# A change to a kernel

A Trainium2 kernel in raw Bass. Each change is traced through the code before it is run; then its result is given, and at the end why.

## The inputs

From the reference program:

~~~python
D_MODEL = 1024
BATCH = 1
SEQ = 512
DEPTH = 2
N_A_LAYERS = DEPTH // 2
N_B_LAYERS = DEPTH - N_A_LAYERS
CONV_WIDTH = 31
FOX_HEADS = 16
FOX_HEAD_DIM = D_MODEL // FOX_HEADS
MEM_LEN = 256
MEM_HEADS = 4
MEM_HEAD_DIM = D_MODEL // MEM_HEADS
D_FF = 4 * D_MODEL
Q_BLOCK = 128
RMS_EPS = 1e-6
LN_EPS = 1e-5
N_MIXERS = 2
N_HEADS = 16
HEAD_DIM = D_MODEL // N_HEADS
CONV_WIDTH_2 = 3
BRANCHES = ((128, 1), (512, 4), (2048, 16))
NUM_BUCKETS = 32
MAX_DISTANCE = 2048
D_FF_2 = ((8 * D_MODEL // 3 + 255) // 256) * 256
EPS = 1e-6
NEG_INF = -1e30
_drawn_inputs = setup_inputs
def setup_inputs(seed=0):
    out = dict(first_inputs(seed))
    for name, value in second_inputs(seed + 1).items():
        if name != "x":
            out[name + "_2"] = value
    return out
def setup_inputs(seed=0):
    import zlib
    import numpy as np
    out = dict(_drawn_inputs(seed))
    spreads = {}
    factors = {'norm_mem_g': 8.0,
     'norm_memsrc_g': 6.78,
     'conv_pw1_b': 4.607,
     'conv_ln_b': 5.295,
     'kv_norm_g': 3.771,
     'rel_bias_2': 3.053}
    for name, (base, spread) in spreads.items():
        noise = np.random.default_rng([zlib.crc32(name.encode()), seed]).standard_normal(out[name].shape)
        drawn = base * np.exp(spread * noise) if base else spread * noise
        out[name] = __import__('jax').numpy.asarray(drawn.astype(out[name].dtype))
    for name, factor in factors.items():
        out[name] = (out[name] * factor).astype(out[name].dtype)
    return out
~~~

## The kernel

This version passes the check below. Parts that the changes do not touch are left out, as marked.

~~~python
from contextlib import ExitStack, contextmanager
import numpy as np
import concourse.bass as bass
from concourse import mybir
P = 128
F32 = mybir.dt.float32
F32R = mybir.dt.float32r
ALU = mybir.AluOpType
ACT = mybir.ActivationFunctionType
AX_X = mybir.AxisListType.X
D = 1024
S = 512
DC = D // P
TB = S // P
MEM = 256
MB = MEM // P
D_FF = 4 * D
# ... lines 18 to 23 stand in the diff
BRANCHES = ((128, 1), (512, 4), (2048, 16))
RMS_EPS, LN_EPS = 1e-6, 1e-5
MASKED = -1e30
SLOTS = 4
COLS = 512
GCOLS = 640
SBUF_BASE = 16640
GROUP = {
# ... lines 32 to 47 stand in the diff
PROLOGUE = dict(pe_side=2 + DC, psum_read=4, step=3)
def prep_counts(first, n, split=True, squares=True):
    c = {}
    if split:
        c.update(part_hi=n, part_lo=n)
    if squares:
        c.update(squared=n, step=sum(1 if p == 0 else 2 for p in range(first, first + n)))
    return c
VECTORS = {}
def vector_rows():
    rows, at = [], 0
# ... lines 59 to 64 left out
        VECTORS[name] = at
# ... lines 66 to 85 left out
        self.eng, self.count, self.index, self.per, self.parity = eng, {}, None, {}, 0
    def at(self, name, more=0):
        v = max(self.count.get(name, 0) + more, 0)
        return v if self.index is None else v + self.index * self.per.get(name, 0)
# ... lines 90 to 94 left out
        before = dict(self.count)
# ... lines 96 to 106 left out
    return {**GROUP[kind], "tiles": tiles}
# ... lines 108 to 112 left out
def attention_counts(kind):
    n = MEM_HEADS if kind == "mem" else HEADS
    c = {k: TB * n for k in ("scored", "maxed", "expd", "summed")}
    c["normed"] = (TB - 1) * n
    c.update({k: n for k in ("normed_last", "turned", "turned_hi", "turned_lo", "weighed", "out_hi", "out_lo")})
    if kind != "mem":
        c.update(tables=n // 2, shifted=TB * n)
    if kind == "fox":
        c["masked"] = n
    return c
def schedule(b, e, upto):
    def do(step, counts, *args, **kw):
        if step in e:
            e[step](*args, **kw)
        b.add(**counts)
    def groups(kind, src, rhs, dst=None, first=False, tiles=4, g=0, n=1, c0=None, **kw):
        for i in range(n):
            do("group", group_counts(kind, tiles), kind, src, g + i, rhs, dst, first and i == 0, tiles,
               at=(g if c0 is None else c0) + i, **kw)
            b.parity ^= 1
    def normed(kind, src, rhs, dst=None, n=1, **kw):
        do("group", {**group_counts(kind, 4), **STATS}, kind, src, 0, rhs, dst, True, 4, at=0, stats=True, **kw)
        b.parity ^= 1
        groups(kind, src, rhs, dst, n=n - 1, g=1, **kw)
    def add(src, rhs, gain=None, tiles=4, fresh=True, bias=None, row0=0, split=True):
        for g in range(2):
            do("group", group_counts("add", tiles), "add", src, g, rhs, None, fresh and g == 0, tiles,
               at=g, bias=bias, row0=row0)
            b.parity ^= 1
# ... lines 142 to 157 stand in the diff
        rounds = D_FF // D
        per_round = {}
        for part in (group_counts("relu2", 4), group_counts("relu2", 4),
# ... lines 161 to 170 left out
    def swiglu(layer, next_gain, split=True):
        src, down = f"glu2{layer}", f"down2{layer}"
# ... lines 173 to 175 left out
        add(down, "mid", row0=D)
        rest = (D_FF2 - 2 * D) // 256
        groups("gate", src, "h", "mid", g=8, n=rest, c0=0)
# ... lines 179 to 196 stand in the diff
    mem_attention(0, gain("norm_ff_g"))
    if upto <= 2:
        return do("dump", {})
# ... lines 200 to 204 left out
    do("columns", COLUMNS)
    groups("proj", "fox_v", "h", "v", n=2, rows=TB)
    do("gates", GATES)
# ... lines 208 to 213 stand in the diff
    mem_attention(1, gain("norm_ff_g", 1))
    if upto <= 5:
        return do("dump", {})
# ... lines 217 to 230 left out
    groups("proj", "dil_k", "h", "k", n=2)
    do("columns", COLUMNS)
    groups("proj", "dil_v", "h", "v", n=2, rows=TB)
# ... lines 234 to 240 left out
def build(nc, A, out, upto=99):
    with ExitStack() as ctx:
        build_in(nc, A, out, ctx, upto)
def build_in(nc, A, out, ctx, upto):
    def sem(name):
        return ctx.enter_context(nc.semaphore(name))
    KB = 1024
# ... lines 248 to 252 left out
    def at(name, shape, dt, offset):
        return nc.alloc_sbuf_tensor_at(name, shape, dt, offset=offset)
    rows, n_rows = vector_rows()
    R_X, R_H, R_MID = region(16 * KB), region(32 * KB), region(32 * KB)
    R_ST, R_W = region(16 * KB), region(32 * KB)
    R_A0, R_A1, R_T = region(32 * KB), region(32 * KB), region(8 * KB)
# ... lines 259 to 267 left out
    rstd, acc = at("rstd", [P, S], F32, region(2 * KB)), at("acc", [P, S], F32, region(2 * KB))
    ident, ones = at("ident", [P, P], F32, region(512)), at("ones", [P, P], F32, region(512))
    mask = at("mask", [P, P], F32, region(512))
    vec = at("vec", [P, n_rows], F32, region((n_rows * 4 + 31) // 32 * 32))
    small = at("small", [P, 64], F32, region(256))
    xnat = at("xnat", [P, TB, D], F32, R_MID)
    vrow = at("vrow", [P, 4, P], F32, R_A0)
    g_tab = at("g_tab", [HEADS, GCOLS], F32, R_A0 + 2 * KB)
# ... lines 276 to 287 stand in the diff
    wf_hi, wf_lo = at("wf_hi", [P, DC, P], F32R, R_A0 + 4 * KB), at("wf_lo", [P, DC, P], F32R, R_A0 + 8 * KB)
    f_t = at("f_t", [HEADS, 4, S], F32, R_A0 + 16 * KB)
    WID = 1280
    prob = [at(f"prob{i}", [P, WID], F32, R_H + i * 5 * KB) for i in range(2)]
    pt_hi = [at(f"pt_hi{i}", [P, WID], F32R, R_H + (10 + 10 * i) * KB) for i in range(2)]
    pt_lo = [at(f"pt_lo{i}", [P, WID], F32R, R_H + (15 + 10 * i) * KB) for i in range(2)]
    operand = {"h": (h_hi, h_lo), "mid": (mid_hi, mid_lo), "q": (q_hi, q_lo), "k": (k_hi, k_lo),
               "hm": (hm_hi, hm_lo), "km": (km_hi, km_lo), "vm": (vm_hi, vm_lo), "v": (v_hi, v_lo)}
    ps = ctx.enter_context(nc.psum_tensor("ps", [P, 8, S], F32))
# ... lines 297 to 302 stand in the diff
    tile_loaded = [sem(f"tile_loaded{i}") for i in range(SLOTS)]
    tile_hi, tile_lo = sem("tile_hi"), sem("tile_lo")
    tiles_used = sem("tiles_used")
    psum_read = sem("psum_read")
    t_ready = sem("t_ready")
    gated = sem("gated")
    part_hi, part_lo = sem("part_hi"), sem("part_lo")
    squared = sem("squared")
    step = sem("step")
# ... lines 312 to 317 stand in the diff
    scored, shifted, maxed, expd = (sem(n) for n in ("scored", "shifted", "maxed", "expd"))
    masked, summed, turned = sem("masked"), sem("summed"), sem("turned")
    normed_p, normed_last = sem("normed"), sem("normed_last")
    turned_hi, turned_lo, weighed = sem("turned_hi"), sem("turned_lo"), sem("weighed")
    out_hi, out_lo = sem("out_hi"), sem("out_lo")
    def column(j):
        return vec[:, j:j + 1]
# ... lines 325 to 328 left out
    TILES = dry.count["tiles"]
    def loaded_at(b, ahead):
        n = b.count.get("tiles", 0) + ahead
        v = 32 * (n // SLOTS + 1)
        if b.index is not None:
            v = v + b.index * (32 // SLOTS * b.per["tiles"])
# ... lines 335 to 338 left out
        to = operand[dst][lo]
# ... lines 340 to 351 left out
    for name, first, n in rows:
# ... lines 353 to 355 left out
        done = 0
# ... lines 357 to 372 left out
        def pair(wa, wb, off_a=0, off_b=0):
# ... lines 374 to 386 left out
        for layer in range(2):
# ... lines 388 to 391 left out
        def group(kind, src, g, rhs, dst, fresh, tiles, row0=0, **_):
            nonlocal stage_at
            for j in range(tiles):
                slot, _v = loaded_at(b, j)
                stage_at = stage[:, slot]
                sp.wait_ge(tile_lo, b.at("tiles", j - SLOTS + 1))
                for to, frm in src_of[src](g, j, row0):
                    sp.dma_start(to, frm).then_inc(tile_loaded[slot], 16)
        stage_at = None
        schedule(b, dict(group=group), upto)
        sp.wait_ge(stored, 16)
    @block.gpsimd
    def _(pool):
# ... lines 405 to 413 left out
        def group(kind, src, g, rhs, dst, fresh, tiles, **_):
            for j in range(tiles):
                slot, _v = loaded_at(b, j)
# ... lines 417 to 423 stand in the diff
                if kind != "fox" or h >= heads:
                    return
                pool.wait_ge(table_in[h % 2], 16 * (b.count.get("tables", 0) + h // 2 + 1))
                if h >= 2:
                    pool.wait_ge(shifted, b.at("shifted", TB * (h - 1)))
                pool.tensor_tensor(t[:, 2 + h % 2, :].rearrange("p (i k) -> p i k", i=TB),
                                   t[:, h % 2, :].rearrange("p (i k) -> p i k", i=TB),
                                   mask[:, :].unsqueeze(1).broadcast_to([P, TB, P]), ALU.add).then_inc(masked, 1)
            pool.wait_ge(part_lo, b.at("part_lo"))
            diagonals(0)
            for h in range(heads):
                diagonals(h + 1)
                for i in range(TB - 1):
# ... lines 437 to 452 stand in the diff
                    pe.wait_ge(psum_read, b.at("psum_read"))
                    sums(4 - base)
                if fresh:
                    pe.wait_ge(part_lo, b.at("part_lo", j + 1 - tiles))
                slot, _v = loaded_at(b, j)
                pe.wait_ge(tile_lo, b.at("tiles", j + 1))
                for a in range(2):
                    k = 2 * j + a
                    for n in range(rows or 4):
                        c = slice(n * P, (n + 1) * P)
                        if rows:
                            passes = ((r_hi[:, k, c], w_hi[:, slot, a, :]), (r_hi[:, k, c], w_lo[:, slot, a, :]),
                                      (r_lo[:, k, c], w_hi[:, slot, a, :]))
                        else:
                            passes = ((w_hi[:, slot, a, c], r_hi[:, k, :]), (w_hi[:, slot, a, c], r_lo[:, k, :]),
                                      (w_lo[:, slot, a, c], r_hi[:, k, :]))
                        for m, (lhs, mov) in enumerate(passes):
                            last = pe.matmul(ps[:, base + n, 0:width], lhs, mov, start=k == 0 and m == 0,
                                             stop=k == 2 * tiles - 1 and m == 2)
                last.then_inc(tiles_used, 1)
            if stats:
                pe.wait_ge(act_side, b.at("act_side", 1))
        def prologue():
# ... lines 476 to 484 left out
            last.then_inc(pe_side, 1)
            pe.wait_ge(x_in, 16)
            for c in range(DC):
                if c < 2:
                    pe.wait_ge(step, c + 1)
                for i in range(TB):
# ... lines 491 to 511 stand in the diff
            pe.wait_ge(psum_read, b.at("psum_read", -2))
            pe.wait_ge(rstd_ready, b.at("rstd_ready"))
            for i in range(TB):
                last = pe.transpose(ps[:, bank, i * P:(i + 1) * P], rstd[:, i * P:(i + 1) * P], ident[:, :])
            last.then_inc(pe_side, 1)
            pe.wait_ge(step, b.at("step", 1))
        def gates():
# ... lines 519 to 527 left out
            last.then_inc(pe_side, 1)
            pe.wait_ge(step, b.at("step", 3))
        def final_norm(gain):
            pe.wait_ge(step, b.at("step"))
# ... lines 532 to 542 stand in the diff
                for i in range(TB):
                    if h and mem:
                        pe.wait_ge(expd, b.at("expd", TB * (h - 1) + i + 1))
# ... lines 546 to 590 left out
        def output():
            pe.wait_ge(step, b.at("step"))
            for n in range(2 * TB):
                for a in range(4):
# ... lines 595 to 602 stand in the diff
        def split_tiles(first, n):
            for m in range(first, first + n):
                if b.index is None and b.count.get("tiles", 0) + m >= TILES:
                    return
                slot, v = loaded_at(b, m)
                act.wait_ge(tile_loaded[slot], v)
                act.wait_ge(tiles_used, b.at("tiles", m - SLOTS + 1))
                act.activation(w_hi[:, slot], stage[:, slot], ACT.Copy).then_inc(tile_hi, 1)
        def root(bank, eps):
            act.activation(rstd[:, :], ps[:, bank, :], ACT.Sqrt, scale=1.0 / D, bias=eps_col(eps)).then_inc(act_side, 1)
        def eps_col(eps):
            return small[:, 40:41] if eps == RMS_EPS else small[:, 41:42]
        def group(kind, src, g, rhs, dst, fresh, tiles, at=0, stats=False, rows=None, width=S, **_):
            split_tiles(SLOTS, tiles - 1)
# ... lines 617 to 628 stand in the diff
                act.wait_ge(t_ready, b.at("t_ready", 1))
                act.activation(mid_hi[:, 2 * at:2 * at + 2, :], t[:, 2:4, :], ACT.Copy).then_inc(part_hi, 1)
            if kind in ("relu2", "bmul"):
                for a in range(2):
                    act.wait_ge(t_ready, b.at("t_ready", a + 1))
# ... lines 634 to 668 stand in the diff
                if not whole:
                    act.wait_ge(psum_read, b.at("psum_read", m + 1 - n))
# ... lines 671 to 674 left out
                if squares:
# ... lines 676 to 678 left out
                    act.activation(t[:, a:a + 2, :], x[:, 2 * p:2 * p + 2, :], ACT.Square).then_inc(squared, 1)
        def steps_after(first, m):
            return sum(1 if p == 0 else 2 for p in range(first, first + m))
        def prep_all(gain, squares=True):
            act.wait_ge(psum_read, b.at("psum_read"))
# ... lines 684 to 697 stand in the diff
                last.then_inc(gated, 1)
                act.wait_ge(gated, b.at("gated", p + 1))
                act.activation(mid_hi[:, 2 * p:2 * p + 2, :], conv[:, 2 * p:2 * p + 2, :], ACT.Copy).then_inc(part_hi, 1)
        def gates():
# ... lines 702 to 714 left out
        def final_norm(gain):
            act.wait_ge(pe_side, b.at("pe_side", 1))
            root(4 * b.parity, RMS_EPS)
        def gates_load():
# ... lines 719 to 725 stand in the diff
            wid = 2 * S if mem else WID
            def load_table(h):
                if mem or h >= heads:
                    return
                if kind == "fox":
                    src = bass.AP(negc_dram.tensor, h * S, [[0, P], [1, S]])
                else:
                    src = bass.AP(skew_dram.tensor, h * P * GCOLS + P - 1, [[GCOLS - 1, P], [1, S]])
# ... lines 734 to 768 left out
        def output():
            act.wait_ge(t_ready, b.at("t_ready", 2 * TB))
            act.dma_start(out[0].rearrange("(i p) d -> p i d", p=P), xnat[:, :, :]).then_inc(stored, 16)
        def dump():
# ... lines 773 to 780 stand in the diff
        b = Book(dve)
        rstd2 = rstd[:, :].unsqueeze(1).broadcast_to([P, 2, S])
        def lo_of(to, value, hi):
            return dve.tensor_tensor(to, value, hi.bitcast(F32), ALU.subtract)
# ... lines 785 to 789 left out
        def group(kind, src, g, rhs, dst, fresh, tiles, at=0, stats=False, rows=None, width=S, scale=None,
# ... lines 791 to 797 left out
            dve.wait_ge(tiles_used, b.at("tiles", tiles))
            for a in range(2):
                bank, here = ps[:, base + 2 * a:base + 2 * a + 2, :], t[:, 2 * a:2 * a + 2, :]
                if kind == "add":
                    cs = range(4 * at + 2 * a, 4 * at + 2 * a + 2)
# ... lines 803 to 817 left out
                elif scale:
                    last = dve.scalar_tensor_tensor(out=here, in0=bank, scalar=scale, in1=rstd2, op0=ALU.mult,
                                                    op1=ALU.mult)
# ... lines 821 to 835 stand in the diff
                dve.tensor_tensor(t[:, 2:4, :], t[:, 0:2, :], t[:, 2:4, :], ALU.mult).then_inc(t_ready, 1)
                dve.wait_ge(part_hi, b.at("part_hi", 1))
                cs = slice(2 * at, 2 * at + 2)
                lo_of(mid_lo[:, cs, :], t[:, 2:4, :], mid_hi[:, cs, :]).then_inc(part_lo, 1)
            if kind in ("relu2", "bmul"):
                for a in range(2):
                    here, cs = t[:, 2 * a:2 * a + 2, :], slice(4 * at + 2 * a, 4 * at + 2 * a + 2)
# ... lines 843 to 849 left out
                for a in range(2):
                    here, cs = t[:, 2 * a:2 * a + 2, :], slice(4 * at + 2 * a, 4 * at + 2 * a + 2)
# ... lines 852 to 873 left out
        def prologue():
            dve.memset(small[:, 40:41], RMS_EPS)
            dve.memset(small[:, 41:42], LN_EPS)
            dve.wait_ge(pe_side, 1)
            dve.tensor_copy(vec[:, :], ps[:, 0, 0:n_rows]).then_inc(step, 1)
            dve.wait_ge(pe_side, 2)
            dve.wait_ge(rows_in, ROWS_IN)
            dve.tensor_tensor(g_tab[:, :], flat(ps[0:HEADS, 1:3, :], GCOLS), g_log[:, :], ALU.add).then_inc(step, 1)
# ... lines 882 to 900 stand in the diff
        def take(p, a, done):
            if p == 0:
                dve.tensor_tensor(acc[:, :], t[:, a, :], t[:, a + 1, :], ALU.add).then_inc(step, 1)
                return done + 1
            dve.tensor_tensor(t[:, a, :], t[:, a, :], t[:, a + 1, :], ALU.add).then_inc(step, 1)
# ... lines 906 to 908 left out
        def prep(gain, first, n, split, squares=True, whole=False):
            done = 0
            for m in range(n):
# ... lines 912 to 914 left out
                if split:
# ... lines 916 to 919 left out
                    last.then_inc(part_lo, 1)
                if squares:
                    dve.wait_ge(squared, b.at("squared", m + 1))
                    done = take(p, 2 * (p % 2), done)
        def prep_all(gain, squares=True):
# ... lines 925 to 963 stand in the diff
            for p in range(4):
                c = conv[:, 2 * p:2 * p + 2, :]
                dve.tensor_tensor(c, c, rstd2, ALU.mult).then_inc(step, 1)
            for p in range(4):
                cs = slice(2 * p, 2 * p + 2)
                dve.wait_ge(part_hi, b.at("part_hi", p + 1))
                lo_of(mid_lo[:, cs, :], conv[:, cs, :], mid_hi[:, cs, :]).then_inc(part_lo, 1)
        def columns():
# ... lines 972 to 975 left out
        def gates():
# ... lines 977 to 992 left out
        def final_norm(gain):
            dve.wait_ge(act_side, b.at("act_side", 1))
            dve.reciprocal(rstd[:, :], rstd[:, :]).then_inc(rstd_ready, 1)
            dve.wait_ge(rstd_ready, b.at("rstd_ready", 1))
            dve.wait_ge(psum_read, b.at("psum_read"))
            for c in range(DC):
                last = dve.scalar_tensor_tensor(out=x[:, c, :], in0=x[:, c, :], scalar=column(gain + c),
# ... lines 1000 to 1006 stand in the diff
            wid = 2 * S if mem else WID
            def shift(h, i):
# ... lines 1009 to 1056 left out
                    out_parts(h - 2)
        def output():
            for n in range(2 * TB):
# ... lines 1060 to 1066 stand in the diff
          "conv_ln_b", "conv_pw2_w", "conv_pw2_b", "kv_norm_g", "kvf_w", "fgate_b", "fox_wq", "fox_wo",
          "final_norm_g", "mix_norm_2", "ffn_norm_2", "final_norm_2", "conv_w_in_2", "conv_kernel_2",
          "conv_w_out_2", "attn_w_qkv_2", "attn_w_out_2", "rel_bias_2", "ffn_w_gate_2", "ffn_w_up_2",
# ... lines 1070 to 1084 left out
~~~

## The check

Each version is built for the chip and then run in the instruction-level simulator with its race detector on. The run must end, and the outputs must be finite and agree with the reference within bounds. A version can fail by a data race, a semaphore race, a deadlock, NaN or inf, wrong values, a read of memory that it has not written, or a refusal by the build. The simulator fills memory that was never written with NaN and refuses most reads of bytes that still belong to an earlier tile. The race detector takes semaphore waits and drains, with what follows from them, as order. Queue order serves between TensorE's matmuls and transposes, except in the row-tile case below; on another engine it does not order a compute instruction's write after an earlier compute instruction's read, whatever the distance. It also counts as data races, when nothing orders them, two engines on one PSUM bank and 32-partition quadrant, reads included; two matmuls from different row tiles of one tiling mode into one bank and quadrant; and two Pool instructions in which different Q7 cores both read or both write the same 16 partitions, the cores being counted from each operand's start partition. A wait on an engine's compute instruction covers its earlier compute instructions. Most reads of SBUF or PSUM bytes last written under another tensor's name are refused, padding included.

## Change 1, to the kernel above

~~~diff
--- before.py
+++ after.py
@@ -18,6 +18,8 @@
 D_FF2 = 2816
 TAPS = 31
 PAD = TAPS - 1
+DVE_PAIRS = 3
+ROUNDS = [(0, 5), (5, 5), (10, 5), (15, 4), (19, 4), (23, 4), (27, 4)]
 HEADS, HEAD_DIM = 16, 64
 MEM_HEADS, MEM_HEAD_DIM = 4, 256
 BUCKETS, MAX_DISTANCE = 32, 2048
@@ -32,16 +34,18 @@
     "relu2": dict(psum_read=2, t_ready=2, part_hi=2, part_lo=2),
     "gate": dict(psum_read=2, gated=1, t_ready=1, part_hi=1, part_lo=1),
     "glu": dict(psum_read=2, gated=1, t_ready=1),
+    "glu_split": dict(psum_read=2, gated=1, t_ready=1, part_hi=1, part_lo=1),
     "cu": dict(psum_read=2, step=4),
     "bmul": dict(psum_read=2, t_ready=2, part_hi=2, part_lo=2),
     "proj": dict(psum_read=2, part_hi=2, part_lo=2),
     "add": dict(psum_read=2),
 }
 STATS = dict(pe_side=1, act_side=1, rstd_ready=1)
-MEM_TURN = dict(act_side=3, step=3, pe_side=4, part_hi=4, part_lo=4)
-LN_MEAN, LN_CENTRE, LN_SQUARES, LN_SCALE = 7, 1 + 4, 7, 4
-LAYER_NORM = dict(pe_side=2, act_side=1, rstd_ready=1, step=LN_MEAN + LN_CENTRE + LN_SQUARES + LN_SCALE,
-                  squared=4, gated=4, part_hi=4, part_lo=4)
+MEM_ROWS = dict(act_side=3, step=3)
+MEM_TURN = dict(pe_side=4, part_hi=4, part_lo=4)
+LN_CENTRE, LN_SQUARES = 1 + 4, 7
+LN_CENTRED = dict(pe_side=1, step=LN_CENTRE + LN_SQUARES, squared=4)
+LN_SCALED = dict(pe_side=1, act_side=1, rstd_ready=1, step=4, gated=4, part_hi=4, part_lo=4)
 GATES = dict(act_side=1 + 3, step=2 + 4, pe_side=1)
 COLUMNS = dict(pe_side=1, step=1)
 FINAL_NORM = dict(pe_side=1, act_side=1, rstd_ready=1, step=4)
@@ -142,16 +146,12 @@
             if gain is not None:
                 do("prep", prep_counts(2 * g, 2, split), gain, 2 * g, 2, split)
     def mem_kv_groups(layer):
-        return [lambda g=g: groups("proj", f"mem_wk{layer}", "hm", "km", g=g, width=MEM)
+        return [lambda g=g: groups("proj", f"mem_wk{layer}", "hm", "km", g=g, width=MEM, settled=True)
                 for g in range(2)] + \
                [lambda g=g: groups("proj", f"mem_wv{layer}", "hm", "vm", g=g, rows=MB) for g in range(2)]
     def mem_attention(layer, next_gain):
-        if layer:
-            do("mem_turn", MEM_TURN, layer)
-            for f in mem_kv_groups(layer):
-                f()
         normed("proj", f"mem_wq{layer}", "h", "q", n=2, scale=MEM_HEAD_DIM ** -0.5)
-        do("attend", attention_counts("mem"), "mem")
+        do("attend", attention_counts("mem"), "mem", layer)
         add(f"mem_wo{layer}", "q", gain=next_gain, fresh=False)
     def ff(layer, next_gain, split=True):
         up, down = f"ff_w1{layer}", f"ff_w2{layer}"
@@ -179,18 +179,45 @@
         add(down, "mid", gain=next_gain, tiles=rest, row0=2 * D, split=split)
     def gain(name, layer=0):
         return VECTORS[name] + DC * layer
+    def mem_turn(layer):
+        do("mem_turn", MEM_TURN, layer)
+        b.parity ^= 1
+    pair_taps = [(p, k) for p in range(DVE_PAIRS) for k in range(TAPS)]
+    def taps(n):
+        while n and pair_taps:
+            p, k = pair_taps[0]
+            m = min(n, TAPS - k)
+            del pair_taps[:m]
+            n -= m
+            do("conv", dict(step=2 * m), p, k, m)
     do("prologue", PROLOGUE)
-    do("mem_turn", MEM_TURN, 0)
     do("prep_all", prep_counts(0, 4), gain("norm_mix_g"))
-    kv = mem_kv_groups(0)
-    for g in range(4):
-        if g == 0:
-            normed("glu", "pw1", "h")
-        else:
-            groups("glu", "pw1", "h", g=g)
-        do("conv", dict(step=2 * TAPS), g)
-        kv[g]()
-    do("layer_norm", LAYER_NORM)
+    normed("glu", "pw1", "h")
+    do("mem_rows", MEM_ROWS)
+    mem_turn(1)
+    taps(10)
+    groups("glu", "pw1", "h", g=1, after_turn=True)
+    for group in mem_kv_groups(1):
+        taps(7)
+        group()
+    mem_turn(0)
+    taps(14)
+    groups("glu", "pw1", "h", g=2, after_turn=True)
+    do("keys_out", {})
+    taps(13)
+    groups("glu_split", "pw1", "h", g=3, settled=True)
+    keys0, keys1, values0, values1 = mem_kv_groups(0)
+    for group in (keys0, keys1):
+        taps(7)
+        group()
+    taps(25)
+    do("conv_pe", dict(psum_read=2))
+    b.parity ^= 1
+    taps(TAPS * DVE_PAIRS)
+    values0()
+    do("ln_centred", LN_CENTRED)
+    values1()
+    do("ln_scaled", LN_SCALED)
     add("pw2", "mid", gain=gain("norm_mem_g"), bias="conv_pw2_b")
     if upto <= 1:
         return do("dump", {})
@@ -208,6 +235,7 @@
     do("prep_all", prep_counts(0, 4, squares=False), gain("norm_mix_g", 1), squares=False)
     groups("proj", "fox_wq", "h", "q", n=2, first=True, scale=HEAD_DIM ** -0.5)
     do("attend", attention_counts("fox"), "fox")
+    do("keys_back", {})
     add("fox_wo", "q", gain=gain("norm_mem_g", 1), fresh=False)
     if upto <= 4:
         return do("dump", {})
@@ -276,12 +304,19 @@
     g_log = at("g_log", [HEADS, GCOLS], F32, R_A0 + 5 * KB)
     onehot_sb = at("onehot_sb", [BUCKETS, GCOLS], F32, R_A0 + 8 * KB)
     relb = at("relb", [BUCKETS, HEADS], F32, R_A0 + 11 * KB)
-    memn, junk = at("memn", [P, MB, D], F32, R_A1), at("junk", [P, D], F32, R_A1 + 8 * KB)
+    memn = at("memn", [P, MB, D], F32, R_A0 + 8 * KB)
+    junk = at("junk", [P, D], F32, R_MID + 28 * KB)
     hm_hi = at("hm_hi", [P, DC, MEM], F32R, R_A0 + 16 * KB)
     hm_lo = at("hm_lo", [P, DC, MEM], F32R, R_A0 + 24 * KB)
     km_hi, km_lo = at("km_hi", [P, DC, MEM], F32R, R_A1), at("km_lo", [P, DC, MEM], F32R, R_A1 + 8 * KB)
     vm_hi, vm_lo = at("vm_hi", [P, MB, D], F32R, R_A1 + 16 * KB), at("vm_lo", [P, MB, D], F32R, R_A1 + 24 * KB)
-    u_pad, conv = at("u_pad", [P, DC, PAD + S], F32, R_MID), at("conv", [P, DC, S], F32, R_A0)
+    kv_parts = at("kv_parts", [P, 8 * D], F32, R_A1)
+    u_pad = at("u_pad", [P, 2 * DVE_PAIRS, PAD + S], F32, R_MID)
+    u_hi = at("u_hi", [P, 2, PAD + S], F32R, R_MID + 13056)
+    u_lo = at("u_lo", [P, 2, PAD + S], F32R, R_MID + 17408)
+    diag = at("diag", [P, 2, 2, 5, P], F32R, R_MID + 21760)
+    tap_hi, tap_lo = at("tap_hi", [P, 2, TAPS], F32R, R_MID + 32000), at("tap_lo", [P, 2, TAPS], F32, R_MID + 32256)
+    conv = at("conv", [P, DC, S], F32, R_A0)
     z_pad, y2 = at("z_pad", [P, 2, 2 + S], F32, R_A1), at("y2", [P, DC, S], F32, R_A0)
     v_hi, v_lo = at("v_hi", [P, TB, D], F32R, R_MID), at("v_lo", [P, TB, D], F32R, R_MID + 16 * KB)
     wf = at("wf", [P, DC, HEADS], F32, R_A0)
@@ -297,6 +332,7 @@
     negc_dram = nc.dram_tensor("negc_dram", (HEADS, S), F32, kind="Internal").ap()
     g_dram = nc.dram_tensor("g_dram", (HEADS, GCOLS), F32, kind="Internal").ap()
     skew_dram = nc.dram_tensor("skew_dram", (HEADS, P * GCOLS), F32, kind="Internal").ap()
+    keys_dram = nc.dram_tensor("keys_dram", (P, 8 * D), F32, kind="Internal").ap()
     onehot, logcount = distance_tables()
     onehot_c = nc.inline_tensor(onehot, "onehot_c").ap()
     logcount_c = nc.inline_tensor(logcount, "logcount_c").ap()
@@ -312,6 +348,9 @@
     pe_side, act_side = sem("pe_side"), sem("act_side")
     rstd_ready = sem("rstd_ready")
     consts = sem("consts")
+    tap_parts, diag_hi, diag_lo = sem("tap_parts"), sem("diag_hi"), sem("diag_lo")
+    diag_used = sem("diag_used")
+    keys_out, keys_back = sem("keys_out"), sem("keys_back")
     rows_in, x_in, mem_in = sem("rows_in"), sem("x_in"), sem("mem_in")
     g_out, skewed, gates_in, negc_out, stored = (sem(n) for n in ("g_out", "skewed", "gates_in", "negc_out", "stored"))
     table_in = [sem("table_in0"), sem("table_in1")]
@@ -417,7 +456,20 @@
                 pool.wait_ge(tile_hi, b.at("tiles", j + 1))
                 pool.tensor_tensor(w_lo[:, slot], stage[:, slot], w_hi[:, slot].bitcast(F32),
                                    ALU.subtract).then_inc(tile_lo, 1)
-        def attend(kind):
+        def conv_pe():
+            pool.wait_ge(tap_parts, 1)
+            taps = vec[:, VECTORS["conv_dw_w"]:VECTORS["conv_dw_w"] + TAPS * DC].rearrange("p (k c) -> p c k", c=DC)
+            pool.tensor_tensor(tap_lo[:, :, :], taps[:, 2 * DVE_PAIRS:, :], tap_hi[:, :, :].bitcast(F32),
+                               ALU.subtract).then_inc(tap_parts, 1)
+            pool.wait_ge(tap_parts, 2)
+            for r in range(2 * len(ROUNDS)):
+                c, (k, n) = r // len(ROUNDS), ROUNDS[r % len(ROUNDS)]
+                if r >= 2:
+                    pool.wait_ge(diag_used, r - 1)
+                pool.tensor_tensor(diag[:, r % 2, 1, 0:n, :], ident[:, :].unsqueeze(1).broadcast_to([P, n, P]),
+                                   tap_lo[:, c, k:k + n].unsqueeze(2).broadcast_to([P, n, P]),
+                                   ALU.mult).then_inc(diag_lo, 1)
+        def attend(kind, layer=0):
             offs, widths, _keys, _pt = attention_shape(kind)
             heads = MEM_HEADS if kind == "mem" else HEADS
             def diagonals(h):
@@ -437,16 +489,19 @@
                     pool.wait_ge(summed, b.at("summed", TB * h + i + 1))
                     row, n = prob[h % 2][:, offs[i]:offs[i] + widths[i]], 4 * (h % 2) + i
                     pool.tensor_scalar(row, row, small[:, 24 + n:25 + n], None, ALU.mult).then_inc(normed_p, 1)
-        schedule(b, dict(group=group, attend=attend), upto)
+        schedule(b, dict(group=group, conv_pe=conv_pe, attend=attend), upto)
     @block.tensor
     def _(pe):
         b = Book(pe)
         def sums(bank):
             pe.matmul(ps[:, bank, :], ones[:, :], acc[:, :], start=True, stop=True).then_inc(pe_side, 1)
-        def group(kind, src, g, rhs, dst, fresh, tiles, stats=False, rows=None, width=S, **_):
+        def group(kind, src, g, rhs, dst, fresh, tiles, stats=False, rows=None, width=S, settled=False,
+                  after_turn=False, **_):
             r_hi, r_lo = operand[rhs]
             base = 4 * b.parity
-            pe.wait_ge(psum_read, b.at("psum_read", -2))
+            pe.wait_ge(psum_read, b.at("psum_read", 0 if after_turn else -2))
+            if settled:
+                pe.wait_ge(part_lo, b.at("part_lo"))
             for j in range(tiles):
                 if stats and j == tiles - 1:
                     pe.wait_ge(step, b.at("step"))
@@ -491,21 +546,37 @@
                     last = pe.transpose(ps[:, c, i * P:(i + 1) * P], xnat[:, i, c * P:(c + 1) * P], ident[:, :])
                 last.then_inc(pe_side, 1)
         def mem_turn(layer):
-            pe.wait_ge(psum_read, b.at("psum_read"))
-            pe.wait_ge(step, b.at("step", 3))
+            pe.wait_ge(psum_read, b.at("psum_read", -2))
+            pe.wait_ge(step, b.at("step"))
             for c in range(DC):
                 for i in range(MB):
                     o = (c % 2) * MEM + i * P
-                    last = pe.transpose(ps[:, c // 2, o:o + P], memn[:, i, c * P:(c + 1) * P], ident[:, :])
+                    last = pe.transpose(ps[:, 4 * b.parity + c // 2, o:o + P], memn[:, i, c * P:(c + 1) * P], ident[:, :])
                 if c % 2:
                     last.then_inc(pe_side, 1)
-            pe.wait_ge(part_lo, b.at("part_lo", 4))
-        def layer_norm():
+        def conv_pe():
+            pe.wait_ge(psum_read, b.at("psum_read", -2))
+            pe.wait_ge(part_lo, b.at("part_lo"))
+            for r in range(2 * len(ROUNDS)):
+                c, (k0, n) = r // len(ROUNDS), ROUNDS[r % len(ROUNDS)]
+                pe.wait_ge(diag_hi, r + 1)
+                pe.wait_ge(diag_lo, r + 1)
+                for m in range(n):
+                    k = k0 + m
+                    for p, (part, u) in enumerate(((0, u_hi), (0, u_lo), (1, u_hi))):
+                        last = pe.matmul(ps[:, 4 * b.parity + c, :], diag[:, r % 2, part, m, :], u[:, c, k:k + S],
+                                         start=k == 0 and p == 0, stop=k == TAPS - 1 and p == 2)
+                last.then_inc(diag_used, 1)
+        def ln_centred():
             pe.wait_ge(psum_read, b.at("psum_read"))
-            pe.wait_ge(step, b.at("step", LN_MEAN))
-            sums(0)
-            pe.wait_ge(step, b.at("step", LN_MEAN + LN_CENTRE + LN_SQUARES))
-            sums(0)
+            pe.wait_ge(step, b.at("step"))
+            for c in range(DC):
+                last = pe.matmul(ps[:, 4 * b.parity + 3, :], ones[:, :], conv[:, c, :], start=c == 0, stop=c == DC - 1)
+            last.then_inc(pe_side, 1)
+        def ln_scaled():
+            pe.wait_ge(psum_read, b.at("psum_read", -2))
+            pe.wait_ge(step, b.at("step"))
+            sums(4 * b.parity + 3)
             pe.wait_ge(act_side, b.at("act_side", 1))
         def columns():
             bank = 4 * b.parity
@@ -532,11 +603,13 @@
             pe.wait_ge(psum_read, b.at("psum_read"))
             sums(4 * b.parity)
             pe.wait_ge(act_side, b.at("act_side", 1))
-        def attend(kind):
+        def attend(kind, layer=0):
             offs, widths, keys, pt = attention_shape(kind)
             mem = kind == "mem"
             heads, dch = (MEM_HEADS, MEM_HEAD_DIM // P) if mem else (HEADS, 1)
             (K_hi, K_lo), (V_hi, V_lo) = operand["km" if mem else "k"], operand["vm" if mem else "v"]
+            if layer:
+                pe.wait_ge(keys_back, 16)
             pe.wait_ge(psum_read, b.at("psum_read"))
             pe.wait_ge(part_lo, b.at("part_lo"))
             def scores(h):
@@ -595,8 +668,8 @@
                     last = pe.transpose(ps[:, n, a * P:(a + 1) * P],
                                         x[:, 4 * (n % 2) + a, n // 2 * P:(n // 2 + 1) * P], ident[:, :])
                 last.then_inc(pe_side, 1)
-        schedule(b, dict(prologue=prologue, group=group, mem_turn=mem_turn, layer_norm=layer_norm,
-                         columns=columns, gates=gates, final_norm=final_norm, attend=attend, output=output), upto)
+        schedule(b, dict(prologue=prologue, group=group, mem_turn=mem_turn, conv_pe=conv_pe,
+                         ln_centred=ln_centred, ln_scaled=ln_scaled, columns=columns, gates=gates, final_norm=final_norm, attend=attend, output=output), upto)
     @block.scalar
     def _(act):
         b = Book(act)
@@ -617,12 +690,15 @@
             if stats:
                 act.wait_ge(pe_side, b.at("pe_side", 1))
                 root(4 - 4 * b.parity, RMS_EPS)
-            if kind == "glu":
+            if kind in ("glu", "glu_split"):
                 act.wait_ge(psum_read, b.at("psum_read", 1))
                 for a in range(2):
                     last = act.activation(t[:, a, :], t[:, a, :], ACT.Sigmoid,
                                           bias=column(VECTORS["conv_pw1_b"] + DC + 2 * at + a))
                 last.then_inc(gated, 1)
+            if kind == "glu_split":
+                act.wait_ge(t_ready, b.at("t_ready", 1))
+                act.activation(u_hi[:, :, PAD:PAD + S], t[:, 0:2, :], ACT.Copy).then_inc(part_hi, 1)
             if kind == "gate":
                 act.wait_ge(psum_read, b.at("psum_read", 1))
                 act.activation(t[:, 0:2, :], t[:, 0:2, :], ACT.Silu).then_inc(gated, 1)
@@ -634,35 +710,55 @@
                     act.activation(mid_hi[:, 4 * at + 2 * a:4 * at + 2 * a + 2, :], t[:, 2 * a:2 * a + 2, :],
                                    ACT.Copy).then_inc(part_hi, 1)
             if kind == "proj":
+                if src == "mem_wk0":
+                    act.wait_ge(keys_out, 16)
                 for a, (to, frm) in enumerate(proj_parts(dst, 0, at, width)):
                     act.wait_ge(psum_read, b.at("psum_read", a + 1))
                     act.activation(to, frm, ACT.Copy).then_inc(part_hi, 1)
             split_tiles(SLOTS + tiles - 1, 1)
         def prologue():
+            act.dma_start(xnat[:, :, :], A["x"][0].rearrange("(i p) d -> p i d", p=P)).then_inc(x_in, 16)
             for r, (frm, n) in row_loads:
                 act.dma_start(r, frm).then_inc(rows_in, 16)
-            act.dma_start(xnat[:, :, :], A["x"][0].rearrange("(i p) d -> p i d", p=P)).then_inc(x_in, 16)
-            act.wait_ge(step, 2)
+            split_tiles(0, SLOTS)
+        def mem_rows():
+            act.wait_ge(step, b.at("step"))
+            act.dma_start(memn[:, :, :], A["mem"][0].rearrange("(i p) d -> p i d", p=P)).then_inc(mem_in, 16)
             act.dma_start(g_dram, g_tab[:, :]).then_inc(g_out, 16)
             act.wait_ge(g_out, 16)
             act.dma_start(skew_dram.rearrange("h (p n) -> h p n", p=P),
                           bass.AP(g_dram.tensor, 0, [[GCOLS, HEADS], [0, P], [1, GCOLS]])).then_inc(skewed, 16)
-            split_tiles(0, SLOTS)
-        def mem_turn(layer):
-            if layer:
-                act.wait_ge(psum_read, b.at("psum_read"))
-            act.dma_start(memn[:, :, :], A["mem"][0].rearrange("(i p) d -> p i d", p=P)).then_inc(mem_in, 16)
-            act.wait_ge(mem_in, 16 * (layer + 1))
+            act.wait_ge(mem_in, 16)
             for i in range(MB):
                 act.activation(junk[:, :], memn[:, i, :], ACT.Square, accum_out=small[:, i:i + 1]).then_inc(act_side, 1)
                 act.wait_ge(act_side, b.at("act_side", i + 1))
             act.activation(small[:, 2:4], small[:, 0:2], ACT.Sqrt, scale=1.0 / D, bias=eps_col(RMS_EPS)).then_inc(act_side, 1)
+        def mem_turn(layer):
             for m in range(4):
                 act.wait_ge(pe_side, b.at("pe_side", m + 1))
                 for a in range(2):
-                    last = act.activation(hm_hi[:, 2 * m + a, :], ps[:, m, a * MEM:(a + 1) * MEM], ACT.Copy,
-                                          scale=column(VECTORS["norm_memsrc_g"] + DC * layer + 2 * m + a))
+                    last = act.activation(hm_hi[:, 2 * m + a, :], ps[:, 4 * b.parity + m, a * MEM:(a + 1) * MEM],
+                                          ACT.Copy, scale=column(VECTORS["norm_memsrc_g"] + DC * layer + 2 * m + a))
                 last.then_inc(part_hi, 1)
+        def keys_out_dma():
+            act.wait_ge(part_lo, b.at("part_lo"))
+            act.dma_start(keys_dram, kv_parts[:, :]).then_inc(keys_out, 16)
+        def keys_back_dma():
+            act.wait_ge(weighed, b.at("weighed"))
+            act.wait_ge(keys_out, 16)
+            act.dma_start(kv_parts[:, :], keys_dram).then_inc(keys_back, 16)
+        def conv_pe():
+            first = VECTORS["conv_dw_w"] + 2 * DVE_PAIRS
+            taps = vec[:, VECTORS["conv_dw_w"]:VECTORS["conv_dw_w"] + TAPS * DC].rearrange("p (k c) -> p c k", c=DC)
+            act.activation(tap_hi[:, :, :], taps[:, 2 * DVE_PAIRS:, :], ACT.Copy).then_inc(tap_parts, 1)
+            for r in range(2 * len(ROUNDS)):
+                c, (k, n) = r // len(ROUNDS), ROUNDS[r % len(ROUNDS)]
+                if r >= 2:
+                    act.wait_ge(diag_used, r - 1)
+                for m in range(n):
+                    last = act.activation(diag[:, r % 2, 0, m, :], ident[:, :], ACT.Copy,
+                                          scale=column(first + DC * (k + m) + c))
+                last.then_inc(diag_hi, 1)
         def prep(gain, first, n, split, squares=True, whole=False):
             for m in range(n):
                 p = first + m
@@ -684,14 +780,15 @@
             act.wait_ge(step, b.at("step"))
             act.wait_ge(pe_side, b.at("pe_side"))
             prep(gain, 0, 4, True, squares, whole=True)
-        def layer_norm():
+        def ln_centred():
             for p in range(4):
-                act.wait_ge(step, b.at("step", LN_MEAN + (2 if p == 0 else LN_CENTRE + 2 * p - 1)))
+                act.wait_ge(step, b.at("step", p + 2 if p == 0 else LN_CENTRE + 2 * p - 1))
                 act.activation(t[:, 2:4, :], conv[:, 2 * p:2 * p + 2, :], ACT.Square).then_inc(squared, 1)
-            act.wait_ge(pe_side, b.at("pe_side", 2))
-            root(0, LN_EPS)
+        def ln_scaled():
+            act.wait_ge(pe_side, b.at("pe_side", 1))
+            root(4 * b.parity + 3, LN_EPS)
             for p in range(4):
-                act.wait_ge(step, b.at("step", LN_MEAN + LN_CENTRE + LN_SQUARES + p + 1))
+                act.wait_ge(step, b.at("step", p + 1))
                 for c in (2 * p, 2 * p + 1):
                     last = act.activation(conv[:, c, :], conv[:, c, :], ACT.Silu,
                                           scale=column(VECTORS["conv_ln_g"] + c), bias=column(VECTORS["conv_ln_b"] + c))
@@ -719,7 +816,7 @@
             act.wait_ge(psum_read, b.at("psum_read"))
             act.dma_start(wf[:, :, :], A["kvf_w"][:, 2 * D:2 * D + HEADS].rearrange("(k p) n -> p k n", p=P)).then_inc(gates_in, 16)
             act.dma_start(small[0:HEADS, 50:51], A["fgate_b"].rearrange("(h a) -> h a", a=1)).then_inc(gates_in, 16)
-        def attend(kind):
+        def attend(kind, layer=0):
             offs, widths, keys, pt = attention_shape(kind)
             mem = kind == "mem"
             heads = MEM_HEADS if mem else HEADS
@@ -773,8 +870,9 @@
             act.wait_ge(psum_read, b.at("psum_read"))
             act.wait_ge(step, b.at("step"))
             act.dma_start(out[0].rearrange("(p a) d -> p (a d)", p=P), x[:, :, :].rearrange("p c s -> p (c s)")).then_inc(stored, 16)
-        schedule(b, dict(prologue=prologue, group=group, mem_turn=mem_turn, prep=prep, prep_all=prep_all,
-                         layer_norm=layer_norm, gates=gates, gates_load=gates_load, final_norm=final_norm,
+        schedule(b, dict(prologue=prologue, group=group, mem_rows=mem_rows, mem_turn=mem_turn, prep=prep,
+                         prep_all=prep_all, keys_out=keys_out_dma, keys_back=keys_back_dma, conv_pe=conv_pe,
+                         ln_centred=ln_centred, ln_scaled=ln_scaled, gates=gates, gates_load=gates_load, final_norm=final_norm,
                          attend=attend, output=output, dump=dump), upto)
     @block.vector
     def _(dve):
@@ -821,15 +919,18 @@
                 else:
                     last = dve.tensor_tensor(here, bank, rstd2, ALU.mult)
                 last.then_inc(psum_read, 1)
-            if kind == "glu":
+            if kind in ("glu", "glu_split"):
                 dve.wait_ge(psum_read, b.at("psum_read", 2))
                 dve.wait_ge(gated, b.at("gated", 1))
                 for a in range(2):
                     c = 2 * at + a
-                    last = dve.scalar_tensor_tensor(out=u_pad[:, c, PAD:PAD + S], in0=t[:, 2 + a, :],
-                                                    scalar=column(VECTORS["conv_pw1_b"] + c), in1=t[:, a, :],
-                                                    op0=ALU.add, op1=ALU.mult)
+                    to = u_pad[:, c, PAD:PAD + S] if kind == "glu" else t[:, a, :]
+                    last = dve.scalar_tensor_tensor(out=to, in0=t[:, 2 + a, :], in1=t[:, a, :],
+                                                    scalar=column(VECTORS["conv_pw1_b"] + c), op0=ALU.add, op1=ALU.mult)
                 last.then_inc(t_ready, 1)
+            if kind == "glu_split":
+                dve.wait_ge(part_hi, b.at("part_hi", 1))
+                lo_of(u_lo[:, :, PAD:PAD + S], t[:, 0:2, :], u_hi[:, :, PAD:PAD + S]).then_inc(part_lo, 1)
             if kind == "gate":
                 dve.wait_ge(psum_read, b.at("psum_read", 2))
                 dve.wait_ge(gated, b.at("gated", 1))
@@ -882,19 +983,22 @@
             for p in range(4):
                 dve.wait_ge(pe_side, 2 + 2 * p + 2)
                 dve.tensor_copy(x[:, 2 * p:2 * p + 2, :], ps[:, 2 * p:2 * p + 2, :]).then_inc(psum_read, 1)
+            dve.memset(u_hi[:, :, 0:PAD].bitcast(F32), 0.0)
+            dve.memset(u_lo[:, :, 0:PAD].bitcast(F32), 0.0)
             dve.memset(u_pad[:, :, 0:PAD], 0.0).then_inc(step, 1)
-        def mem_turn(layer):
+        def mem_rows():
             dve.wait_ge(act_side, b.at("act_side", 3))
             dve.reciprocal(small[:, 2:4], small[:, 2:4]).then_inc(step, 1)
             dve.wait_ge(step, b.at("step", 1))
             for i in range(MB):
                 dve.tensor_scalar(memn[:, i, :], memn[:, i, :], small[:, 2 + i:3 + i], None, ALU.mult).then_inc(step, 1)
+        def mem_turn(layer):
             for m in range(4):
                 dve.wait_ge(part_hi, b.at("part_hi", m + 1))
                 for a in range(2):
                     c = 2 * m + a
                     last = dve.scalar_tensor_tensor(
-                        out=hm_lo[:, c, :], in0=ps[:, m, a * MEM:(a + 1) * MEM],
+                        out=hm_lo[:, c, :], in0=ps[:, 4 * b.parity + m, a * MEM:(a + 1) * MEM],
                         scalar=column(VECTORS["norm_memsrc_g"] + DC * layer + c), in1=hm_hi[:, c, :].bitcast(F32),
                         op0=ALU.mult, op1=ALU.subtract)
                 last.then_inc(part_lo, 1)
@@ -925,39 +1029,51 @@
             dve.wait_ge(psum_read, b.at("psum_read"))
             dve.wait_ge(step, b.at("step"))
             prep(gain, 0, 4, True, squares, whole=True)
-        def conv_taps(g):
-            cs = (2 * g, 2 * g + 1)
+        def conv_taps(pair, first, n):
+            cs = (2 * pair, 2 * pair + 1)
             w = VECTORS["conv_dw_w"]
-            dve.wait_ge(t_ready, b.at("t_ready"))
-            for c in cs:
-                dve.tensor_scalar(conv[:, c, :], u_pad[:, c, 0:S], column(w + c), column(VECTORS["conv_dw_b"] + c),
-                                  ALU.mult, ALU.add).then_inc(step, 1)
-            now = b.at("step")
-            with dve.Fori(1, TAPS) as k:
+            if first == 0:
+                dve.wait_ge(t_ready, b.at("t_ready"))
+                dve.wait_ge(g_out, 16)
+                dve.wait_ge(pe_side, b.at("pe_side"))
+                for c in cs:
+                    dve.tensor_scalar(conv[:, c, :], u_pad[:, c, 0:S], column(w + c), column(VECTORS["conv_dw_b"] + c),
+                                      ALU.mult, ALU.add).then_inc(step, 1)
+                n -= 1
+                first = 1
+                now = b.at("step", 2)
+            else:
+                now = b.at("step")
+            if n == 0:
+                return
+            with dve.Fori(first, first + n) as k:
                 for a, c in enumerate(cs):
-                    dve.wait_ge(step, k * 2 + (now + a - 1))
+                    dve.wait_ge(step, k * 2 + (now + a - 1 - 2 * first))
                     dve.scalar_tensor_tensor(out=conv[:, c, :], in0=u_pad[:, c, bass.ds(k, S)],
                                              scalar=vec[:, bass.ds(k * DC + (w + c), 1)], in1=conv[:, c, :],
                                              op0=ALU.mult, op1=ALU.add).then_inc(step, 1)
-        def layer_norm():
+        def conv_pe():
+            dve.wait_ge(diag_used, 2 * len(ROUNDS))
+            for a in range(2):
+                c = 2 * DVE_PAIRS + a
+                dve.tensor_scalar(conv[:, c, :], ps[:, 4 * b.parity + a, :], column(VECTORS["conv_dw_b"] + c), None,
+                                  ALU.add).then_inc(psum_read, 1)
+        def ln_centred():
+            dve.wait_ge(psum_read, b.at("psum_read"))
+            dve.wait_ge(part_lo, b.at("part_lo"))
             dve.wait_ge(step, b.at("step"))
-            for m in range(LN_MEAN):
-                dve.tensor_tensor(acc[:, :], conv[:, 0, :] if m == 0 else acc[:, :], conv[:, m + 1, :],
-                                  ALU.add).then_inc(step, 1)
-                dve.wait_ge(step, b.at("step", m + 1))
-            done = LN_MEAN
             dve.wait_ge(pe_side, b.at("pe_side", 1))
-            dve.tensor_scalar(t[:, 0, :], ps[:, 0, :], 1.0 / D, None, ALU.mult).then_inc(step, 1)
-            done += 1
-            dve.wait_ge(step, b.at("step", done))
+            dve.tensor_scalar(t[:, 0, :], ps[:, 4 * b.parity + 3, :], 1.0 / D, None, ALU.mult).then_inc(step, 1)
+            dve.wait_ge(step, b.at("step", 1))
             mean2 = t[:, 0, :].unsqueeze(1).broadcast_to([P, 2, S])
             for p in range(4):
                 c = conv[:, 2 * p:2 * p + 2, :]
                 dve.tensor_tensor(c, c, mean2, ALU.subtract).then_inc(step, 1)
-                done += 1
+            done = LN_CENTRE
             for p in range(4):
                 dve.wait_ge(squared, b.at("squared", p + 1))
                 done = take(p, 2, done)
+        def ln_scaled():
             dve.wait_ge(act_side, b.at("act_side", 1))
             dve.reciprocal(rstd[:, :], rstd[:, :]).then_inc(rstd_ready, 1)
             dve.wait_ge(rstd_ready, b.at("rstd_ready", 1))
@@ -1000,7 +1116,7 @@
                                                 in1=rstd[:, :], op0=ALU.mult, op1=ALU.mult)
                 if c % 2:
                     last.then_inc(step, 1)
-        def attend(kind):
+        def attend(kind, layer=0):
             offs, widths, keys, pt = attention_shape(kind)
             mem = kind == "mem"
             heads = MEM_HEADS if mem else HEADS
@@ -1060,7 +1176,8 @@
                 dve.wait_ge(pe_side, b.at("pe_side", n + 1))
                 dve.tensor_copy(xnat[:, n // 2, S * (n % 2):S * (n % 2) + S], ps[:, n, :]).then_inc(t_ready, 1)
         schedule(b, dict(prologue=prologue, group=group, mem_turn=mem_turn, prep=prep, prep_all=prep_all,
-                         conv=conv_taps, layer_norm=layer_norm, gates=gates, columns=columns,
+                         mem_rows=mem_rows, conv=conv_taps, conv_pe=conv_pe, ln_centred=ln_centred,
+                         ln_scaled=ln_scaled, gates=gates, columns=columns,
                          final_norm=final_norm, attend=attend, output=output), upto)
 INPUTS = ["x", "mem", "norm_mix_g", "norm_mem_g", "norm_memsrc_g", "norm_ff_g", "mem_wq", "mem_wk", "mem_wv",
           "mem_wo", "ff_w1", "ff_w2", "conv_pw1_w", "conv_pw1_b", "conv_dw_w", "conv_dw_b", "conv_ln_g",
~~~

### Trace

1. The hunks, in order.
- Constants: `DVE_PAIRS = 3`, `ROUNDS` (31 taps in 7 rounds).
- Counts: `glu_split`, `MEM_ROWS`, `MEM_TURN`, `LN_CENTRED`, `LN_SCALED`.
- Key groups get `settled`; layer 1's key/value work leaves `mem_attention`.
- Schedule: `mem_rows`, `mem_turn(1)`, layer 1 groups, `mem_turn(0)`, `keys_out`, `glu_split`, `conv_pe`, split layer norm; `keys_back` after fox attention.
- Buffers: `memn` to `R_A0+8K`, `junk` to `R_MID+28K`; new `kv_parts` (`R_A1`), `u_hi`, `u_lo`, `diag`, `tap_hi`, `tap_lo`, `keys_dram`; six semaphores.
- Pool: `conv_pe` writes `tap_lo` and the low `diag`.
- PE: group waits, parity banks in `mem_turn`, `conv_pe`, `ln_*`, `keys_back` wait.
- ACT: `glu_split`, `keys_out` wait, prologue drops `wait_ge(step, 2)`, `mem_rows`, two key DMAs, `conv_pe`, `ln_*`.
- DVE: `glu_split`, two memsets, chunked taps, `conv_pe`, `ln_*`.

2. Layout in `R_MID` (32768 bytes). `u_pad` is 6·542·4 = 13008, below 13056. `u_hi` is 4336 bytes and ends at 17392; `u_lo` ends at 21744; `diag` is 10240 bytes and ends at 32000; `tap_hi` ends at 32248, `tap_lo` at 32504. Everything fits. `junk` (28672 to 32768) overlaps `diag` and the tap tensors. Its writes are followed by `act.wait_ge(act_side, ...)`, ACT writes `tap_hi` later, and Pool starts behind `tap_parts >= 1`. `junk` itself is never read. The new memsets follow `wait_ge(pe_side, 10)`, so the `xnat` transposes are finished.

3. The dropped `act.wait_ge(step, 2)`. The `g_tab` DMA now sits in `mem_rows` behind `act.wait_ge(step, b.at("step"))`, a count of at least 3 + 7. That also covers `onehot_sb` and `relb`, which `memn` overwrites: step 2 came after `pe_side >= 2`. `split_tiles` reads only `stage`, so it never needed the wait.

4. PSUM parity. `normed("glu")` uses banks 0–3 with stats in bank 4. `mem_turn(1)` writes 4–7; can ACT's `root` still be reading bank 4? The group ends with `pe.wait_ge(act_side, b.at("act_side", 1))`, which answers no. Glu g=1 takes 0–3 with `after_turn`, so it waits for all `psum_read`. `mem_wk1` g=0 takes 4–7, whose readers were ACT and DVE in `mem_turn`; `settled` waits for `part_lo` = all, and this replaces the removed `wait_ge(part_lo, 4)` for `hm_lo` too. After four groups the parity is 1 again. `mem_turn(0)` writes 4–7 behind `psum_read −2`, which is the third group, the last user of those banks. ACT rewrites `hm_hi` after `pe_side`, incremented by a transpose that follows the last `mem_wv1` matmul in the TensorE queue.

5. Taps. The chunks 10, 7, 7, 7 finish pair 0; the fourth `taps(7)` opens pair 1; 14 and then 10 of the 13 finish it; 3, 7, 7 and 14 of the 25 finish pair 2. For `first == 0`, `now = step+2`, `first = 1`: k=1, a=0 waits step+1, the init of its own channel; a=1 waits step+2. For `first = 10`: k=10 waits now−1 and now, the previous chunk's last two taps; k=16, a=1 waits now+12, its predecessor. Each chunk adds 2m. `conv[:,1]` and `conv[:,2]` overlap `g_tab` (2K to 4.5K): `dve.wait_ge(g_out, 16)` orders that. `conv[:,4:6]` overlaps `memn`: pair 2 opens after `mem_turn(0)` with `wait_ge(pe_side, b.at("pe_side"))`. Pair p opens after glu g=p, behind `t_ready`. From its second trip a chunk waits on a tap issued after the preceding group, which orders later DVE writes of `t` after earlier DVE reads.

6. `keys_out`. `kv_parts = at("kv_parts", [P, 8 * D], F32, R_A1)` spans 32 KB, exactly `km_hi`, `km_lo`, `vm_hi`, `vm_lo` at 8 KB each. The line is `act.dma_start(keys_dram, kv_parts[:, :])`. Timing: `act.wait_ge(part_lo, b.at("part_lo"))` covers the last low part, and so the high parts. Who writes these bytes under the name `kv_parts` before this read? The projections write `to = operand[dst][lo]`, and `operand` maps `"km"` and `"vm"` to the four separate tensors. The only write to `kv_parts` is in `keys_back_dma`, scheduled after fox attention and itself behind `keys_out >= 16`. So at the first read every byte was last written under another tensor's name, and the check refuses such a read. This does not depend on the schedule.

7. The way back has the same fault mirrored. `act.dma_start(kv_parts[:, :], keys_dram)` writes under `kv_parts`; layer 1's attention then reads `operand["km"]` and `operand["vm"]`. The order is given by `pe.wait_ge(keys_back, 16)`, but the names differ again. It is met much later than step 6.

8. Overwrite by layer 0. ACT waits `keys_out >= 16` at `mem_wk0` before writing `km_hi`; the value groups come later on ACT, and the low parts need the high parts as input. The DVE lines for `proj` are left out.

9. `conv_pe`. Round r waits `diag_hi` and `diag_lo` ≥ r+1; both producers wait `diag_used ≥ r−1` for r ≥ 2, so r=2 reuses slot 0 after round 0, and r=13 reuses slot 1 after round 11. Rounds with n=4 write and read only m = 0..3. `start` is set at k=0, p=0, in r=0 (c=0) and r=7 (c=1), one bank per channel. `u[:, c, 30:542]` is in bounds; the pads are memset and the rest is written in `glu_split`, covered by `part_lo`. Pool reads `tap_lo` behind `tap_parts ≥ 2`. DVE reads the banks after `diag_used ≥ 14`. Parity: g=2 at 0, `glu_split` 1, keys 0 and 1, `conv_pe` 0; `psum_read −2` is `keys0`, the last user of banks 0–3.

10. Layer norm. `values0` uses banks 4 and 5, then parity is 0 and `ln_centred` accumulates in bank 3 behind all `psum_read` and `step`. `values1` is `mem_wv0` with `rows=MB`, so only banks 0 and 1 are written, not bank 3. `ln_scaled` uses bank 7, which `values0` also left unwritten. ACT's p=0 waits step+2 (mean and first centring); p=1 waits 6, the first `take`; p=3 waits 10. Since `take` adds 1, 2, 2, 2 from 5, the values 6, 8, 10 are the ends of takes 0, 1, 2.

11. Legality. Pool touches only SBUF; DVE reads one PSUM input per instruction; both key DMAs are F32 to F32, with no cast on the ACT queue. Pool writing F32R `diag` and ACT `Copy` with a pointer scale are SBUF operands at 4-byte alignment. On an F32 memset of pads later read as F32R matmul operands, the Trainium skill does not say; a build refusal there is possible but not shown.

12. Weighing. The semaphore, bank and overlap checks before `keys_out` close. The read of `kv_parts` in step 6 is certain on every schedule and comes first in the run; step 7 follows it; a build refusal is only possible. The forecast is a refused read of bytes that belong to other tensors, at the `keys_out` DMA.

Verdict before the run: it reads memory that it has not written, or goes out of bounds (chance of passing: 10 in 100).

### Result

The version read memory that it had not written, or went out of bounds.

~~~text
RuntimeError: Attempt to read data for sbuf tensor kv_parts_83 (id: 40) accessed memory that's potentially conflicting with
  - km_hi_79 (line 282, 
~~~

## Trying a fix

Step 6 found this fault, and step 7 its mirror: `kv_parts_83` is the source of the `keys_out` DMA, and `km_hi_79`, on line 282, is the first conflicting owner. Both directions must name the four tensors as F32 views, and every wait must count four DMAs, 64.

~~~diff
--- before.py
+++ after.py
@@ -311,5 +311,5 @@
     km_hi, km_lo = at("km_hi", [P, DC, MEM], F32R, R_A1), at("km_lo", [P, DC, MEM], F32R, R_A1 + 8 * KB)
     vm_hi, vm_lo = at("vm_hi", [P, MB, D], F32R, R_A1 + 16 * KB), at("vm_lo", [P, MB, D], F32R, R_A1 + 24 * KB)
-    kv_parts = at("kv_parts", [P, 8 * D], F32, R_A1)
+    kv_parts = [part[:, :, :].bitcast(F32).rearrange("p a b -> p (a b)") for part in (km_hi, km_lo, vm_hi, vm_lo)]
     u_pad = at("u_pad", [P, 2 * DVE_PAIRS, PAD + S], F32, R_MID)
     u_hi = at("u_hi", [P, 2, PAD + S], F32R, R_MID + 13056)
@@ -610,5 +610,5 @@
             (K_hi, K_lo), (V_hi, V_lo) = operand["km" if mem else "k"], operand["vm" if mem else "v"]
             if layer:
-                pe.wait_ge(keys_back, 16)
+                pe.wait_ge(keys_back, 64)
             pe.wait_ge(psum_read, b.at("psum_read"))
             pe.wait_ge(part_lo, b.at("part_lo"))
@@ -712,5 +712,5 @@
             if kind == "proj":
                 if src == "mem_wk0":
-                    act.wait_ge(keys_out, 16)
+                    act.wait_ge(keys_out, 64)
                 for a, (to, frm) in enumerate(proj_parts(dst, 0, at, width)):
                     act.wait_ge(psum_read, b.at("psum_read", a + 1))
@@ -743,9 +743,11 @@
         def keys_out_dma():
             act.wait_ge(part_lo, b.at("part_lo"))
-            act.dma_start(keys_dram, kv_parts[:, :]).then_inc(keys_out, 16)
+            for i, part in enumerate(kv_parts):
+                act.dma_start(keys_dram[:, i * 2 * D:(i + 1) * 2 * D], part).then_inc(keys_out, 16)
         def keys_back_dma():
             act.wait_ge(weighed, b.at("weighed"))
-            act.wait_ge(keys_out, 16)
-            act.dma_start(kv_parts[:, :], keys_dram).then_inc(keys_back, 16)
+            act.wait_ge(keys_out, 64)
+            for i, part in enumerate(kv_parts):
+                act.dma_start(part, keys_dram[:, i * 2 * D:(i + 1) * 2 * D]).then_inc(keys_back, 16)
         def conv_pe():
             first = VECTORS["conv_dw_w"] + 2 * DVE_PAIRS
~~~

Each DMA now reads or writes the tensor its partner uses, four slices of 2048 words fill the 8192 of `keys_dram`, and 64 means all have landed. F32 views on both sides avoid a cast on the ACT queue. The build could still refuse F32R matmul operands that a DMA wrote as F32. A fault hidden so far could also show: `values1` may rewrite `t` while the last `take` reads it. A pass is somewhat more likely than not. Chance of passing: 58 in 100.

The patched version passed the check.

The pass confirms the renamed views, the 64 counts and the build's acceptance of matmul operands that a DMA wrote as F32; it was not run on a chip. The same bytes move behind waits at the same places, counted to 64 instead of 16, so the patch only quiets the check, with four DMAs each way for one. The way back was not tested alone. The forecast's risk to `t` was a guess at left-out lines, and no race was reported.

## Why change 1 failed

The rule comes from the check's description: most reads of bytes last written under another tensor's name are refused. Before the change, layer 1's keys and values were computed inside `mem_attention`, and both written and read through `operand`, so the names agreed. By the code, `act.wait_ge(part_lo, b.at("part_lo"))` already ordered the outward read after the writes, so only the checker objects.

The trace in hindsight. Step 6 decided it and holds. Step 7's mirrored fault was never reached in the failing run, and the patched version removes it by writing back under the part names. The pass settles step 11's doubt: the build accepted the F32 memset of the F32R pads. Steps 6 and 8 rested partly on left-out lines (`proj_parts` and the DVE `proj` writes); the message confirms the writer's name for step 6. Step 3's count of 7 for `prep_all` and step 10's ends of takes rest on `prep_counts` and the `LN_` constants, as part of `take` is left out.

To carry over. When a change places a new tensor over bytes that other named tensors own, find the last writer's name before each read, under the new name and under the old ones. A view of the existing tensor keeps the name; a new allocation at the same offset does not.
